# Transformer layers with attention, retention, feed-forward, gated convolution and sparse attention

A Trainium2 kernel in Tile, and a series of changes to it. Each change is traced through the code, then its result is given.

The kernel runs several layers over 512 tokens of width 1024, with matmuls fed by operands split into high and low F32R parts and accumulated in PSUM. `Weights` streams and splits weight blocks ahead of use, `job` queues the large products, and generators on `bg` and `fill` and plain calls on `later` slip attention work between them. `merge` weights three attention groups, transposes them and sums them into `oa`; the sparse attention walks 32 units, with `s_stream` producing softmax pieces that `pT` transposes and `pv` multiplies. `rsqrt` takes a bit-trick guess through three Newton steps that leave a factor of -8192, which `RS` removes. Dependencies are derived from the tiles in the order in which the code names them, and each tag shares a fixed number of slots.

## The inputs

The reference program's inputs, by name, type and shape:

~~~text
x: float32 [1, 512, 1024]
norm1_g: float32 [1, 1024]
w_in: float32 [1, 1024, 12800]
q_norm_g: float32 [1, 12, 128]
k_norm_g: float32 [1, 12, 128]
ret_gn_g: float32 [1, 2048]
ret_gn_b: float32 [1, 2048]
w_proj_a: float32 [1, 512, 1024]
w_proj_b: float32 [1, 2048, 1024]
w_out: float32 [1, 1024, 1024]
norm2_g: float32 [1, 1024]
w_up: float32 [1, 1024, 4096]
w_down: float32 [1, 4096, 1024]
a_norm_2: float32 [1, 1024]
a_w_in_2: float32 [1, 1024, 8192]
a_conv_w_2: float32 [1, 3, 2048]
a_w_out_2: float32 [1, 2048, 1024]
kv_norm_2: float32 [1024]
w_kv_2: float32 [1024, 1536]
cmp_pos_k_2: float32 [32, 64]
cmp_w1_k_2: float32 [2048, 256]
cmp_w2_k_2: float32 [256, 64]
cmp_pos_v_2: float32 [32, 64]
cmp_w1_v_2: float32 [2048, 256]
cmp_w2_v_2: float32 [256, 64]
b_norm_2: float32 [1, 1024]
b_w_in_2: float32 [1, 1024, 2096]
b_w_out_2: float32 [1, 1024, 1024]
final_norm_2: float32 [1024]
~~~

## The kernel

This version passes the check below. Parts that the changes do not touch are left out, as marked.

~~~python
import math
from collections import deque
from contextlib import ExitStack
import numpy as np
import concourse.bass as bass
import concourse.tile as tile
from concourse import mybir
from concourse._compat import with_exitstack
from concourse.masks import make_identity
F32 = mybir.dt.float32
F32R = mybir.dt.float32r
BF16 = mybir.dt.bfloat16
I32 = mybir.dt.int32
AF = mybir.ActivationFunctionType
ALU = mybir.AluOpType
AX = mybir.AxisListType
PSUM = bass.MemoryType.PSUM
DRAM = bass.MemoryType.DRAM
S = 512
D = 1024
NEG = -1e30
EPS = 1e-6
RS = -1.0 / 8192
RATE = (3.2, 1.7, 1.7, 2.0)
import os
VEC = {}
# ... lines 27 to 31 left out
NVEC = sum(v[1] for v in VEC.values())
class Weights:
    def __init__(self, nc, pool, ahead=1, ahead_dma=2):
        self.nc, self.pool = nc, pool
        self.plan, self.raws, self.ready = [], deque(), deque()
        self.n_dma = self.n_split = self.n_out = 0
        self.ahead, self.ahead_dma = ahead, ahead_dma
        self.todo, self.lazy, self.sub = deque(), False, nc.vector
    def raws_in(self, pool, bufs):
        while self.raws:
            self._split()
        self.raw_pool, self.raw_bufs = pool, bufs
    def _dma(self):
# ... lines 45 to 49 left out
        for j in range(0, nk, kt):
            raw = self.raw_pool.tile([128, 1024], F32, tag="raw", name="raw", bufs=self.raw_bufs)
# ... lines 52 to 61 left out
    def _split(self):
# ... lines 63 to 66 left out
        for j, raw in parts:
            wh, wl = (
                self.pool.tile([128, 1024], F32R, tag=t, name=t, bufs=4)[:, :kt * n].rearrange("p (k c) -> p k c", k=kt)
# ... lines 70 to 88 left out
    def step(self, n=1):
        for _ in range(n):
            if self.todo:
                self.todo.popleft()()
    def get(self):
        self.n_out += 1
        self.step(len(self.todo))
        while self.n_dma < min(self.n_out + self.ahead_dma, len(self.plan)):
            self._dma()
        while self.n_split < min(self.n_out + self.ahead, len(self.plan)):
            self._split()
        return self.ready.popleft()
@with_exitstack
def block_kernel(ctx, tc, I, out):
    nc = tc.nc
    V, A, G, PE = nc.vector, nc.scalar, nc.gpsimd, nc.tensor
    P = 128
    cp = ctx.enter_context(tc.tile_pool(name="cp", bufs=1))
    wp = ctx.enter_context(tc.tile_pool(name="wp", bufs=4))
    st = ctx.enter_context(tc.tile_pool(name="st", bufs=4))
    dr = ctx.enter_context(tc.tile_pool(name="dr", bufs=1, space=DRAM))
    psg = ctx.enter_context(tc.tile_pool(name="psg", bufs=4, space=PSUM))
    psa = ctx.enter_context(tc.tile_pool(name="psa", bufs=1, space=PSUM))
    xin = I["x"][0].rearrange("(t p) d -> p t d", p=P)
    vec = cp.tile([P, NVEC], F32, name="vec")
    A.dma_start(out=vec, in_=I["vecs"])
    ident = cp.tile([P, P], F32, name="ident")
    make_identity(nc, ident)
    def vcol(name, a=None, b=None):
        o, n = VEC[name]
        return vec[:, o + (a or 0):o + (n if b is None else b)]
    ws = Weights(nc, wp)
    bg = deque()
    def tick(n=1):
        for _ in range(n):
            while bg:
                try:
                    next(bg[0])
                    break
                except StopIteration:
                    bg.popleft()
    def finish(gen):
        while gen in bg:
            tick()
    def rsqrt(dst, src, n, by=V):
        a = st.tile([P, 24], F32, tag="rs_a", name="rs_a")[:, :n]
        V.tensor_single_scalar(a.bitcast(I32), src.bitcast(I32), 1, op=ALU.logical_shift_right)
        V.tensor_scalar(dst.bitcast(I32), a.bitcast(I32), -1, 0x5F3759DF, op0=ALU.mult, op1=ALU.add)
        for c in (1.0, -2.0, 16.0):
            if n == 1:
                if by is V:
                    V.scalar_tensor_tensor(a, dst, src, dst, op0=ALU.mult, op1=ALU.mult)
                else:
                    by.tensor_scalar(a, dst, src, dst, op0=ALU.mult, op1=ALU.mult)
            else:
                V.tensor_mul(a, dst, dst)
                V.tensor_mul(a, a, src)
            if by is not V:
                by.tensor_scalar(dst, a, -3.0 * c * c, dst, op0=ALU.add, op1=ALU.mult)
            else:
                V.scalar_tensor_tensor(dst, a, -3.0 * c * c, dst, op0=ALU.add, op1=ALU.mult)
    def split_T(dst_h, dst_l, t, src, gain=None):
        for b in range(2):
            ps = psa.tile([P, 4, P], F32, tag="tr", name="tr", bufs=2)
            for k in range(4):
                PE.transpose(ps[:, k], src[:, (4 * b + k) * P:(4 * b + k + 1) * P], ident)
            oh = dst_h[:, 4 * b:4 * b + 4, t * P:(t + 1) * P]
            ol = dst_l[:, 4 * b:4 * b + 4, t * P:(t + 1) * P]
            if gain is None:
                A.activation(oh, ps, AF.Copy)
                V.tensor_sub(ol, ps, oh.bitcast(F32))
            else:
                y = rp.tile([P, 4, P], F32, tag="gx", name="gx", bufs=2)
                g = vcol(gain, 4 * b, 4 * b + 4)
                V.tensor_tensor(y, ps, g[:, :, None].to_broadcast([P, 4, P]), op=ALU.mult)
                A.activation(oh, y, AF.Copy)
                V.tensor_sub(ol, y, oh.bitcast(F32))
    def norm(src, xs, scale=None, by=V):
        v = st.tile([P, 1], F32, tag="msq", name="msq")
        A.activation(xs, src, AF.Square, scale=1.0 if scale is None else scale, accum_out=v)
        V.tensor_scalar(v, v, 1.0 / D, EPS, op0=ALU.mult, op1=ALU.add)
        r = st.tile([P, 1], F32, tag="rstd", name="rstd")
        rsqrt(r, v, 1, by)
        if scale is not None:
            by.tensor_tensor(r, r, scale, op=ALU.mult)
        V.tensor_scalar(xs, src, r, RS, op0=ALU.mult, op1=ALU.mult)
    late = []
    def arrive(t, xs, gain=None):
        x = cur["x"]
        if t < 2:
            late.append(lambda: split_T(*x, t, xs, gain))
        else:
            split_T(*x, t, xs, gain)
    def mm3(ps, lh, ll, rh, rl, start, stop, check=True):
        PE.matmul(ps, lh, rh, start=start, stop=False, skip_group_check=not check)
        PE.matmul(ps, lh, rl, start=False, stop=False, skip_group_check=not check)
        PE.matmul(ps, ll, rh, start=False, stop=stop, skip_group_check=not check)
    def gemm7(op, evac):
        banks = {}
        for name, o, at_ in (("p1", "a11", "g0"), ("p7", "s3", "g1"), ("p4", "a22", "g1"), ("p5", "s1", "os"),
# ... lines 189 to 191 left out
            if new:
                banks[at_] = [psa.tile([P, 512], F32, tag=at_[i], name="g") if at_ == "os" else
                              psg.tile([P, 512], F32, tag="g", name="g") for i in range(2)]
# ... lines 195 to 201 left out
    def st_unit(w, k0, c0, sums):
        d = {f"w{a + 1}{b + 1}": (w, k0 + 512 * a, 4, [(c0 + 512 * b, 512)], None) for a in range(2) for b in range(2)}
        d.update({n: (sums[n], 0, 4, [(0, 512)], None) for n in sums})
        return [d[n] for n in ("w11", "t3", "t4", "t1", "t2", "w21", "w22")]
    def st_sums(w, k0, c0):
        q = {(a, b): w[k0 + 512 * a:k0 + 512 * a + 512, c0 + 512 * b:c0 + 512 * b + 512]
             for a in range(2) for b in range(2)}
        t = {n: dr.tile([512, 512], F32, name=f"{n}_{len(st_names)}") for n in ("t1", "t2", "t3", "t4")}
        st_names.append(0)
        def put(n, src):
            return lambda: G.dma_start(out=t[n], in_=src)
        def add(n, src):
            return lambda: G.dma_start(out=t[n], in_=src, accum_op=ALU.add)
        return t, [put("t1", q[0, 0]), put("t3", q[0, 1]), add("t1", q[0, 1]), add("t3", q[1, 1]),
                   put("t2", t["t1"]), add("t2", q[1, 1]), put("t4", t["t2"]), add("t4", q[1, 0])]
    def operands(make, hold, first, h, r0, r1, scratch):
        def put(name, src):
            if h == 0:
                hold[name] = [make(name, x) for x in "hl"]
            hi, lo = (x[:, 2 * h:2 * h + 2] for x in hold[name])
            A.activation(hi, src, AF.Copy)
            V.tensor_sub(lo, src, hi.bitcast(F32))
# ... lines 224 to 239 left out
        put("s4", s2)
    def acc7(u, first, last, done, before=False):
        res = cur["res"]
        lo, hi = slice(0, 512), slice(512, 1024)
        def add(dst, ps, op=ALU.add):
            V.tensor_tensor(dst, dst, ps, op=op)
        def add_u(i, u):
            add(res[:, 2 + i, hi], u, ALU.subtract)
            add(res[:, 2 + i, lo], u)
            add(res[:, i, hi], u, ALU.subtract)
# ... lines 250 to 273 left out
    def gemm(xs_mode, xk, nu, evac, pace=1, halves=None):
        banks = [psg.tile([P, 512], F32, tag="g", name="g") for _ in range(4)]
# ... lines 276 to 298 left out
    def job(units, fn):
        ws.plan.extend(units)
        jobs.append(fn)
    def U(w, k0, nk, cols, gain=None, per=4):
        return [(w, k0 + 128 * u, min(per, nk), cols, None if gain is None else vcol(gain, u, u + min(per, nk)))
                for u in range(0, nk, per)]
    xp = ctx.enter_context(tc.tile_pool(name="xp", bufs=1))
    def new_x():
        return (xp.tile([P, 8, S], F32R, tag="xh", name="xh"), xp.tile([P, 8, S], F32R, tag="xl", name="xl"))
    cur = {}
    def xk(k):
        return cur["x"][0][:, k], cur["x"][1][:, k]
    fa, fr = ExitStack(), ExitStack()
    rp = fr.enter_context(tc.tile_pool(name="rp", bufs=1))
    ws.raws_in(rp, 4)
    pa = fa.enter_context(tc.tile_pool(name="pa", bufs=1))
    def page(tag, bufs, dt=F32, shape=(P, 4, S)):
        return pa.tile(list(shape), dt, tag=tag, name=tag, bufs=bufs)
    w_in = I["w_in"][0]
    gq = cp.tile([P, 12], F32, name="gq")
    rg2 = cp.tile([P, 32], F32, name="rg2")
# ... lines 320 to 334 left out
    vdram = {g: dr.tile([S, 512], F32, name=f"vdram{g}") for g in (1, 2)}
    sdram = dr.tile([S, 16], F32, name="sdram")
    wdram = dr.tile([S, 8], F32, name="wdram")
    st12 = cp.tile([P, 4, 16], F32, name="st12")
    st0 = cp.tile([P, 4, 8], F32, name="st0")
    w12 = cp.tile([P, 4, 8], F32, name="w12")
    w0 = cp.tile([P, 4, 4], F32, name="w0")
    def qk_block(g, which, col):
        def run():
            raw = page("rk", 2)
            ssq = st.tile([P, 16], F32, tag="ssq", name="ssq")
            at[which, g] = (raw, ssq)
            def evac(t, ps):
                A.activation(raw[:, t], ps, AF.Copy)
                sq = pa.tile([P, 4, P], F32, tag="s2", name="sq", bufs=8)
                A.activation(sq, ps.rearrange("p (h d) -> p h d", h=4), AF.Square)
                V.tensor_reduce(ssq[:, 4 * t:4 * t + 4], sq, axis=AX.X, op=ALU.add)
            gemm(True, xk, 2, evac, 2)
        job(U(w_in, 0, 8, [(col + g * 512, 512)]), run)
    def v_block(g):
        def run():
# ... lines 356 to 358 left out
            def evac(t, ps):
                if g == 0:
                    A.activation(vp_[:, t], ps, AF.Copy)
                else:
                    tmp = pa.tile([P, 512], F32, tag="s2", name="vtmp", bufs=8)
                    A.activation(tmp, ps, AF.Copy)
                    G.dma_start(out=vd[t * P:(t + 1) * P, :], in_=tmp)
# ... lines 366 to 370 left out
    def s2(shape, name, dt=F32):
        return pa.tile(shape, dt, tag="s2", name=name, bufs=8)
    def attn(g):
        tab = pa.tile([P, 4, 256], F32, tag="tab", name="tab", bufs=1)
        n = 256 if g == 0 else 128
        nc.sync.dma_start(out=tab[:, :, :n], in_=I[f"c_alibi{g}"])
        T = {}
        for which in "kq":
            raw, ssq = at.pop((which, g))
            r = st.tile([P, 16], F32, tag="rk16", name="rk16")
# ... lines 381 to 387 left out
            for h in range(4):
                ps = psa.tile([P, 4, P], F32, tag="tr", name="tr", bufs=2)
# ... lines 390 to 404 left out
        for r in range(4):
# ... lines 406 to 414 left out
            for h0 in range(0, 4, hp):
                ps = psa.tile([P, hp, nk * P], F32, tag="s", name="s")
# ... lines 417 to 427 left out
            po = psa.tile([P, 512], F32, tag="o", name="o")
            for kb in range(nk):
                ps = psa.tile([P, 4, P], F32, tag="tr", name="tr", bufs=2)
                for h in range(4):
                    PE.transpose(ps[:, h], sb[h // hp][:, h % hp, kb * P:(kb + 1) * P], ident)
                pt = s2([P, 4, P], "pt")
                V.tensor_copy(pt, ps)
                for h in range(4):
                    PE.matmul(po[:, h * P:(h + 1) * P], pt[:, h], vv[:, k0 // P + kb, h * P:(h + 1) * P],
                              start=kb == 0 and h == 0, stop=kb == nk - 1 and h == 3, skip_group_check=True)
                yield
            A.activation(oo[:, r], po, AF.Copy)
        if g == 2:
            G.dma_start(out=sdram.rearrange("(a r) s -> a r s", r=4), in_=st12)
    def merge():
        sn = cp.tile([P, 4, 16], F32, name="sn")
        G.dma_start(out=sn, in_=sdram.rearrange("(t p) s -> p t s", p=P))
        wn = cp.tile([P, 4, 8], F32, name="wn")
        e = cp.tile([P, 3, 4, 4], F32, name="e3")
        f = cp.tile([P, 4, 4, 4], F32, name="f3")
# ... lines 448 to 463 left out
        G.dma_start(out=wdram.rearrange("(t p) s -> p t s", p=P), in_=wn)
        G.dma_start(out=w12, in_=wdram.rearrange("(a r) s -> a r s", r=4))
        yield
        o0, o1, o2 = (at.pop(("o", g)) for g in range(3))
        oa = page("v", 1)
        oah, oal = page("tk", 2, F32R), page("tk", 2, F32R)
        at["oa"] = (oah, oal)
        for i in range(4):
            a = o0[:, i].rearrange("p (h d) -> p h d", h=4)
            V.tensor_tensor(a, a, w0[:, i, :, None].to_broadcast([P, 4, P]), op=ALU.mult)
            ps = psa.tile([P, 4, P], F32, tag="tr", name="tr", bufs=2)
            for h in range(4):
                PE.transpose(ps[:, h], o0[:, i, h * P:(h + 1) * P], ident)
            A.activation(oa[:, :, i * P:(i + 1) * P], ps, AF.Copy)
            yield
        for r in range(4):
            a = o1[:, r].rearrange("p (h d) -> p h d", h=4)
            V.tensor_tensor(a, a, w12[:, r, 0:4, None].to_broadcast([P, 4, P]), op=ALU.mult)
            for h in range(4):
                b = o2[:, r, h * P:(h + 1) * P]
                A.activation(b, b, AF.Copy, scale=w12[:, r, 4 + h:5 + h])
            V.tensor_tensor(o1[:, r], o1[:, r], o2[:, r], op=ALU.add)
            yield
            ps = psa.tile([P, 4, P], F32, tag="tr", name="tr", bufs=2)
            for h in range(4):
                PE.transpose(ps[:, h], o1[:, r, h * P:(h + 1) * P], ident)
            own = oa.rearrange("p h (a r) -> p r h a", r=4)[:, r]
            V.tensor_tensor(own, ps, own, op=ALU.add)
            yield
        for h in range(4):
            A.activation(oah[:, h], oa[:, h], AF.Copy)
            V.tensor_sub(oal[:, h], oa[:, h], oah[:, h].bitcast(F32))
            yield
    for g in (1, 2, 0):
        qk_block(g, "k", 1536)
        qk_block(g, "q", 0)
        v_block(g)
    def merge_start():
        at["gen"] = merge()
        bg.append(at["gen"])
    job([], merge_start)
    ya = {}
    def gate_a(cb):
        def run():
            y = page("y", 2)
            ya[cb] = y
            gemm(False, xk, 2, lambda i, ps: A.activation(y[:, i], ps, AF.Tanh, scale=0.5), 2)
        job(U(w_in, 0, 8, [(10752 + cb * 512, 512)]), run)
    def proj_a(cb):
        def run():
            finish(at["gen"])
            oah, oal = at["oa"]
            y = ya[cb]
            gemm(False, lambda k: (oah[:, k], oal[:, k]), 1,
                 lambda i, ps: V.scalar_tensor_tensor(y[:, i], y[:, i], 1.0, ps, op0=ALU.add, op1=ALU.mult))
        job(U(I["w_proj_a"][0], 0, 4, [(cb * 512, 512)]), run)
    sums = {}
# ... lines 521 to 526 left out
    def sum_some(n, after):
        if sum_steps:
            tiny = rp.tile([P, 64], F32, tag="tiny", name="tiny", bufs=1)
            guard = G.tensor_copy(tiny[:, 0:1], after[:, 0:1])
            with tc.issue_after(guard.ins):
                for _ in range(min(n, len(sum_steps))):
                    sum_steps.popleft()()
    bacc = rp.tile([P, 8, S], F32, tag="res", name="bacc")
    rt = {}
    def split2(hi, lo, ps):
        A.activation(hi, ps, AF.Copy)
        V.tensor_sub(lo, ps, hi.bitcast(F32))
    def ret_qk(h):
        def run():
            hi, lo = page("rk", 2, F32R), page("rk", 2, F32R)
            rt["qk", h] = (hi, lo)
            gemm(False, xk, 2, lambda i, ps: split2(hi[:, i], lo[:, i], ps))
            sum_some(4, hi[:, 0].bitcast(F32))
        job(U(w_in, 0, 8, [(4608 + h * 256, 256), (5632 + h * 256, 256)]), run)
    def ret_v(h):
        def run():
            hi, lo = page("tk", 2, F32R), page("tk", 2, F32R)
            rt["v", h] = (hi, lo)
            gemm(True, xk, 2, lambda i, ps: split2(hi[:, i], lo[:, i], ps))
            sum_some(4, hi[:, 0].bitcast(F32))
            rt["gen", h] = ret(h)
            bg.append(rt["gen", h])
        job(U(w_in, 0, 8, [(6656 + h * 512, 512)]), run)
    def ret(h):
        qh, ql = rt.pop(("qk", h))
        vh, vl = rt.pop(("v", h))
        dec = pa.tile([P, 4, 256], F32, tag="tab", name="dec", bufs=1).rearrange("p a b -> p (a b)")[:, :512]
# ... lines 559 to 561 left out
        for i in range(4):
            n = S - i * P
            ps = psa.tile([P, 512], F32, tag="s", name="s")[:, :n]
# ... lines 565 to 579 left out
        for t in range(4):
            ps = psa.tile([P, 512], F32, tag="os"[t % 2], name="o")
# ... lines 582 to 584 left out
            bs = st.tile([P, 6], F32, tag="bs", name="bs")
            mv = st.tile([P, 2], F32, tag="mv", name="mv")
            V.bn_stats(bs, ps)
            V.bn_aggr(mv, bs)
            rs = st.tile([P, 1], F32, tag="rs", name="rs")
# ... lines 590 to 603 left out
        for f in range(4):
            ps = psa.tile([P, 4, P], F32, tag="tr", name="tr", bufs=2)
# ... lines 606 to 615 left out
    def ret_g(h):
        def run():
            sg = page("o", 3)
            def evac(i, ps):
                A.activation(sg[:, i], ps, AF.Tanh, scale=0.5)
                V.scalar_tensor_tensor(sg[:, i], sg[:, i], 1.0, ps, op0=ALU.add, op1=ALU.mult)
            gemm(False, xk, 2, evac)
            rt["sg", h] = sg
            sum_some(4, sg[:, 0])
        job(U(w_in, 0, 8, [(8704 + h * 512, 512)]), run)
# ... lines 626 to 659 left out
            def evac(i, ps):
                t = s2([P, 512], "tb")
                A.activation(t, ps, AF.Tanh, scale=0.5)
                blend(1, i, t)
            gemm(False, xk, 2, evac)
        job(U(w_in, 0, 8, [(11776 + cb * 512, 512)]), run)
    def blend(cb, i, t):
        if i == 0:
            ya["hl", cb] = [page(*(("tk", 2), ("o", 3))[cb], F32R) for _ in range(2)]
        hi, lo = ya["hl", cb]
        V.scalar_tensor_tensor(t, t, 1.0, bacc[:, 4 * cb + i], op0=ALU.add, op1=ALU.mult)
        V.tensor_tensor(t, t, ya[cb][:, i], op=ALU.add)
        A.activation(hi[:, i], t, AF.Copy)
        V.tensor_sub(lo[:, i], t, hi[:, i].bitcast(F32))
# ... lines 674 to 676 left out
    def w_out(cb):
        def run():
            if cb == 0:
                cur["res"] = rp.tile([P, 4, D], F32, tag="res", name="res")
                for t in range(4):
                    nc.scalar.dma_start(out=cur["res"][:, t], in_=xin[:, t])
            def evac(t, ps):
                dst = cur["res"][:, t, cb * 512:(cb + 1) * 512]
                V.scalar_tensor_tensor(dst, ps, 0.5, dst, op0=ALU.mult, op1=ALU.add)
                if cb == 1:
                    if t == 0:
                        cur["x"] = new_x()
                    split_T(*cur["x"], t, cur["res"][:, t], "norm2")
            def yk(k):
                hi, lo = ya["hl", k // 4]
                return hi[:, k % 4], lo[:, k % 4]
# ... lines 693 to 698 left out
    def ffn_start():
        fa.close()
        ff["p"] = fb.enter_context(tc.tile_pool(name="pb", bufs=1))
        ff["u"] = fft("u", (P, 2, 512), "u", 1)
        r2 = ff["r2"] = st.tile([P, 4], F32, tag="r2", name="r2")
        for t in range(4):
            v = st.tile([P, 1], F32, tag="msq", name="msq")
# ... lines 706 to 709 left out
    def fft(name, shape, tag, bufs, dt=F32):
        return ff["p"].tile(list(shape), dt, tag=tag, name=name, bufs=bufs)
    job([], ffn_start)
    def operand_tile(pool, bufs):
        return lambda name, x: pool.tile([P, 4, 256], F32R, tag=name + x, name=name,
                                         bufs=bufs if name in ("a11", "s3") else 1)
    def scratch_tile(pool):
        return lambda: pool.tile([P, 2, 256], F32, tag="sT", name="sT", bufs=3)
# ... lines 718 to 735 left out
            def done(t):
                if t == 2:
                    cur["x"] = new_x()
                if t == 2:
                    ff["xs"] = fft("xs", (P, 2, D), "r0", 1)
                xs = ff["xs"][:, t - 2] if t > 1 else fft("xs", (P, D), "r1", 2)
                norm(cur["res"][:, t], xs, ff["r2"][:, t:t + 1], G)
                arrive(t, xs, "anorm")
                V.tensor_scalar(cur["res"][:, t], cur["res"][:, t], ff["r2"][:, t:t + 1], None, op0=ALU.mult)
# ... lines 745 to 755 left out
    hdram = dr.tile([S, D], F32, name="hdram")
    def conv_start():
        fb.close()
        cv["p"] = fc.enter_context(tc.tile_pool(name="pc", bufs=1))
        cv["u"] = cv["p"].tile([P, 2, 512], F32, name="u")
        cv["taps"] = cv["p"].tile([P, 64], F32, name="taps")
        V.tensor_scalar(cv["taps"][:, :48], vcol("conv"), 0.5, None, op0=ALU.mult)
    job([], conv_start)
    a_in, a_out = I["a_w_in_2"][0], I["a_w_out_2"][0]
    def conv_blocks(j):
        def c_run():
            cv["c", j] = cv["p"].tile([P, 4, S], F32, tag="c", name="c", bufs=3)
            gemm(False, xk, 2, lambda i, ps: A.activation(cv["c", j][:, i], ps, AF.Copy),
                 halves="last" if j == 0 else None)
        def u_run():
            c, taps = cv["c", j], cv["taps"]
            def evac(i, ps):
                vp_ = cv["p"].tile([P, S + 64], F32, tag="vp", name="vp", bufs=2)
# ... lines 774 to 781 left out
        def z_run():
            c = cv["c", j]
            def evac(i, ps):
                s = cv["p"].tile([P, S], F32, tag="s", name="s", bufs=2)
                A.activation(s, ps, AF.Tanh, scale=0.5)
                V.scalar_tensor_tensor(s, s, 1.0, ps, op0=ALU.add, op1=ALU.mult)
                G.tensor_mul(c[:, i], c[:, i], s)
            gemm(False, xk, 2, evac)
# ... lines 790 to 793 left out
            def evac(i, ps):
                V.tensor_mul(c[:, i], ps, c[:, i])
                if i % 2:
                    r0 = cv["c", j - j % 2][:, i - 1:i + 1]
                    operands(operand_tile(cv["p"], 1), cv["y", j // 2], j % 2 == 0, i // 2, r0, c[:, i - 1:i + 1],
                             scratch_tile(cv["p"]))
# ... lines 800 to 804 left out
    def conv_out(m):
        def run():
            def done(t):
                if t == 2:
                    cur["x"] = new_x()
                if t % 2 == 0:
                    cv["xs"] = cv["p"].tile([P, 2, D], F32, tag="c", name="xs", bufs=3)
                norm(cur["res"][:, t], cv["xs"][:, t % 2], None, G)
                arrive(t, cv["xs"][:, t % 2])
                nc.scalar.dma_start(out=hdram[t * P:(t + 1) * P, :], in_=cur["res"][:, t])
# ... lines 815 to 821 left out
    def nsa_start():
# ... lines 823 to 825 left out
        ws.raw_pool = n_["p"] = fd.enter_context(tc.tile_pool(name="pd", bufs=1))
        cm = n_["cmask"] = n_["p"].tile([P, 4, 32], F32, name="cmask")
        rp_ = n_["rope"] = n_["p"].tile([P, 4, 32], F32, name="rope")
        mk = n_["mask"] = n_["p"].tile([P, P], BF16, name="mask")
        ib = n_["ib"] = n_["p"].tile([P, P], BF16, name="ib")
# ... lines 831 to 837 left out
        n_["v"] = n_["p"].tile([P, 4, 2, 4, P], F32R, name="v")
        load_w1("k")
    def t8(name, shape, dt=F32):
        return n_["p"].tile(list(shape), dt, tag="t8", name=name, bufs=8)
    def t4(name, shape, dt=F32):
        return n_["p"].tile(list(shape), dt, tag="t4", name=name, bufs=3)
    def sm(name, shape, dt=F32):
        return n_["p"].tile(list(shape), dt, tag="p", name=name, bufs=8)
    def ms(name, shape, dt=F32):
        return n_["p"].tile(list(shape), dt, tag="ms", name=name, bufs=3)
    def load_w1(nm):
        n_["w1", nm] = []
        for o in range(2):
            w = t8("w1", (P, 8, 256))
            n_["w1", nm].append(w)
            nc.sync.dma_start(out=w, in_=I[f"cmp_w1_{nm}_2"][o * D:(o + 1) * D, :].rearrange("(i p) h -> p i h", p=P))
# ... lines 854 to 857 left out
        def evac(i, ps):
            src = ps.rearrange("p (m two) -> p two m", two=2)
            for e in range(2):
                for o in range(2):
                    dst = ev[64 * o:64 * o + 64, i // 2, 2 * (i % 2) + e]
                    (A.copy if o else V.tensor_copy)(dst, src[64 * e:64 * e + 64, o])
        gemm(False, xk, 2, evac, halves="last")
        bg.append(compress())
    def compress():
        ev = n_["ev"]
        kc = n_["kc"] = n_["p"].tile([P, 4, 2, 32], F32R, name="kc")
        vc = n_["vc"] = n_["p"].tile([P, 4, 2, P], F32, name="vc")
        V.memset(kc.bitcast(F32), 0.0)
        G.memset(vc, 0.0)
        for kv, nm in enumerate("kv"):
# ... lines 873 to 877 left out
            ph = psa.tile([P, 2, 124], F32, tag="o", name="ph")
# ... lines 879 to 897 left out
            if kv == 0:
                pk = psa.tile([P, 4, 31], F32, tag="o", name="pk")
# ... lines 900 to 904 left out
            else:
                pv = psa.tile([P, 4, 64], F32, tag="o", name="pv")
# ... lines 907 to 938 left out
    def gates_run():
        ps = psg.tile([P, 512], F32, tag="g", name="pgate")
        for u in range(2):
            w = ws.get()
            for k in range(4):
                xh_, xl_ = xk(4 * u + k)
                mm3(ps, w[k][0][:, :P], w[k][1][:, :P], xh_, xl_, u == 0 and k == 0, u == 1 and k == 3)
        gt = sm("gt", (48, S))
        A.activation(gt, ps[:48], AF.Tanh, scale=0.5)
        def rest():
            pt = psa.tile([P, 4, 48], F32, tag="tr", name="trg", bufs=2)
            for t in range(4):
                PE.transpose(pt[:, t], gt[:, t * P:(t + 1) * P], ident[:48, :48])
            gates = n_["gates"] = n_["p"].tile([P, 4, 48], F32, name="gates")
            V.tensor_scalar(gates, pt, 1.0, None, op0=ALU.add)
            yield
        bg.append(rest())
        bg.append(cmp_all(0))
    def gate3(t, h0, nh, b):
        return n_["gates"][:, t].rearrange("p (h b) -> p h b", b=3)[:, h0:h0 + nh, b]
    def q_split(dst, ps):
        for o in range(2):
            src = ps[64 * o:64 * o + 64]
            A.activation(dst[o][0:64], src, AF.Copy)
            V.tensor_sub(dst[o][64:128], src, dst[o][0:64].bitcast(F32))
    def q_run():
        n_["q", 0] = t8("q0", (P, 4, 512))
        gemm(True, xk, 2, lambda t, ps: A.activation(n_["q", 0][:, t], ps, AF.Copy, scale=0.125), 2)
    def qT(ps, g, pr, ts):
        for i, t in enumerate(ts):
            PE.transpose(ps[:, i], n_["q", g // 2][:, t, (2 * (g % 2) + pr) * P:(2 * (g % 2) + pr + 1) * P], ident)
    def cmp_all(cb):
        if cb == 0:
            n_["pct"] = t8("pct", (P, 4, 4, P))
        done = None
        for t in range(4):
            qu = []
            for gg in range(2):
                pq = psa.tile([P, 2, P], F32, tag="tr", name="trq", bufs=2)
                for pr in range(2):
                    qT(pq[:, pr:pr + 1], 2 * cb + gg, pr, [t])
                qu.append(ms("qu", (P, 4, P), F32R))
                q_split([qu[gg][:, o::2] for o in range(2)], pq)
            yield
            if done:
                yield
                done()
            ps = psg.tile([P, 8, 2, 32], F32, tag="g", name="sc")
            for gg in range(2):
                for h in range(4):
                    PE.matmul(ps[:, 4 * gg + h].rearrange("p j n -> p (j n)"), qu[gg][:, h],
                              n_["kc"][:, 2 * cb + gg].rearrange("p j n -> p (j n)"), start=True, stop=True)
            p = n_["p"].tile([P, 8, 32], F32, tag="pc", name="pc", bufs=1)
            m = st.tile([P, 8], F32, tag="cm", name="cm")
            d = st.tile([P, 8], F32, tag="cd", name="cd")
            V.tensor_tensor(p, ps[:, :, 1], n_["cmask"][:, t, None, :].to_broadcast([P, 8, 32]), op=ALU.add)
            V.tensor_tensor(p, ps[:, :, 0], p, op=ALU.add)
            V.tensor_reduce(m, p, axis=AX.X, op=ALU.max)
            V.tensor_scalar(m, m, -1e29, None, op0=ALU.max)
            V.tensor_tensor(p, p, m[:, :, None].to_broadcast([P, 8, 32]), op=ALU.subtract)
            A.activation(p, p, AF.Exp)
            yield
# ... lines 1001 to 1003 left out
            V.tensor_tensor(d, d, gate3(t, 8 * cb, 8, 0), op=ALU.mult)
            V.tensor_tensor(p, p, d[:, :, None].to_broadcast([P, 8, 32]), op=ALU.mult)
            rope(n_["q", cb][:, t].rearrange("p (h d) -> p h d", h=8), t, 8)
            def done(t=t, p=p):
                pt = psa.tile([P, 2, P], F32, tag="tr", name="trc", bufs=2)
                for gg in range(2):
                    PE.transpose(pt[:, gg], p[:, 4 * gg:4 * gg + 4].rearrange("p h n -> p (h n)"), ident)
                A.copy(n_["pct"][:, t, 2 * cb:2 * cb + 2], pt)
            yield
        done()
    def z_evac(sz, ps):
        A.activation(sz, ps, AF.Tanh, scale=0.5)
        V.scalar_tensor_tensor(sz, sz, 1.0, ps, op0=ALU.add, op1=ALU.mult)
    job(U(w_kv, 0, 8, [(0, 512)], "kvnorm"), kc_run)
# ... lines 1018 to 1021 left out
    def q_fill():
        n_["q", 1] = t8("q1", (P, 4, 512))
        for b in range(2):
            w = ws.get()
            for t in range(4):
                ps = psg.tile([P, 256], F32, tag="g", name="pq")
# ... lines 1028 to 1035 left out
    def z_fill(*bs):
        for b in bs:
            n_["sz", b] = t4("sz", (P, 2, S))
            w = ws.get()
            for f in range(2):
                ps = psg.tile([P, 512], F32, tag="g", name="pz")
# ... lines 1042 to 1049 left out
    def bo_tile(t, cb, w, kk):
        while any((k // 2, t) not in ydone for k in kk):
            yield
        ps = psg.tile([P, 512], F32, tag="g", name="pbo")
        for i, (k, (wh_, wl_)) in enumerate(zip(kk, w)):
            y = n_["y", k // 2][:, :, k % 2, t * P:(t + 1) * P]
            mm3(ps, y[:, 0], y[:, 1], wh_, wl_, i == 0, i == len(kk) - 1)
            if i < len(kk) - 1:
                yield
        dst = cur["res"][:, t, cb * 512:(cb + 1) * 512]
        V.scalar_tensor_tensor(dst, ps, 0.25, dst, op0=ALU.mult, op1=ALU.add)
        yield
    def bo_fill():
        for cb in range(2):
            w = ws.get()
            for t in (3, 2, 1, 0):
                yield from bo_tile(t, cb, w, range(4))
    ydone = set()
    def bo_last():
# ... lines 1069 to 1072 left out
        w6 = [ws.get() for _ in range(2)]
        fg = t8("fg", (P, D))
        nc.scalar.dma_start(out=fg, in_=I["final_norm_2"].partition_broadcast(P))
        yield
        G.tensor_scalar(fg, fg, RS, None, op0=ALU.mult)
        for t in (3, 2, 1, 0):
            o = t4("o", (P, D))
            src = cur["res"][:, t]
            v = st.tile([P, 2], F32, tag="fsq", name="fsq")
            for cb in range(2):
                w, kk = (w4[cb] + w6[cb], range(4, 8)) if t > 1 else (w6[cb], range(6, 8))
                yield from bo_tile(t, cb, w, kk)
                half = slice(cb * 512, cb * 512 + 512)
                A.activation(sm("sq", (P, 512)), src[:, half], AF.Square, accum_out=v[:, cb:cb + 1])
                G.tensor_tensor(o[:, half], src[:, half], fg[:, half], op=ALU.mult)
                if cb == 0:
                    V.tensor_scalar(v[:, 0:1], v[:, 0:1], 1.0 / D, EPS, op0=ALU.mult, op1=ALU.add)
            yield
            V.scalar_tensor_tensor(v[:, 0:1], v[:, 1:2], 1.0 / D, v[:, 0:1], op0=ALU.mult, op1=ALU.add)
            r = st.tile([P, 1], F32, tag="rstd", name="rstd")
            rsqrt(r, v[:, 0:1], 1)
            for cb in range(2):
                half = slice(cb * 512, cb * 512 + 512)
                if t == 0 and cb:
                    V.tensor_scalar(o[:, half], o[:, half], r, None, op0=ALU.mult)
                else:
                    A.activation(o[:, half], o[:, half], AF.Copy, scale=r)
                (nc.sync if t or cb else nc.scalar).dma_start(out=out[0, t * P:(t + 1) * P, half], in_=o[:, half])
    def k_build(g, s):
        if s == 0:
            n_["kh"] = t8("kh", (P, 2, 2, S), F32R)
        kh = n_["kh"]
        k2 = ms("k2", (P, 4, 2, 64))
        G.tensor_copy(k2, n_["kr"][:, :, s, None, g * 64:(g + 1) * 64].to_broadcast([P, 4, 2, 64]))
        ps = psa.tile([P, 4, P], F32, tag="tr", name="trk", bufs=2)
        for t in range(4):
            PE.transpose(ps[:, t], k2[:, t].rearrange("p a b -> p (a b)"), ident)
        ps = ps.rearrange("p t c -> p (t c)")
        A.activation(kh[:, 0, s], ps, AF.Copy)
        V.tensor_sub(kh[:, 1, s], ps, kh[:, 0, s].bitcast(F32))
    def q_build(g, pr):
        if pr == 0:
            n_["qs"] = t8("qs", (P, 4, S), F32R)
        qs = n_["qs"]
        ps = psa.tile([P, 4, P], F32, tag="tr", name="trq", bufs=2)
        qT(ps, g, pr, range(4))
        q_split([qs[:, 2 * pr + o] for o in range(2)], ps.rearrange("p t c -> p (t c)"))
    units = [(g, t, s) for g in range(4) for t in (3, 2, 1, 0) for s in range(2)]
    at_ = {"live": 0}
    later = deque()
    def width(t):
        return 4 >> (0, 1, 2, 2)[t]
    def s_stream():
        for i, (g, t, s) in enumerate(units):
            if t == 3 and s == 0:
                if g == 2:
                    while bg:
# ... lines 1130 to 1138 left out
            m = st.tile([P, 4], F32, tag="am", name="am")
            d = st.tile([P, 4], F32, tag="ad", name="ad")
            pp = at_[i] = []
            for h0 in range(0, 4, hp):
                yield 1
                ps = psg.tile([P, hp, n], F32, tag="g", name="ps")
                p = sm("p", (P, hp, n))
                for h in range(hp):
                    PE.matmul(ps[:, h, t * P:], n_["ib"], n_["mask"], start=h == 0, stop=False, skip_group_check=True)
                    for j in range(2):
                        PE.matmul(ps[:, h], qs[:, h0 + h, t * P:(t + 1) * P], kh[:, j, s, :n], start=False,
                                  stop=j == 1, skip_group_check=True)
                V.tensor_reduce(m[:, h0:h0 + hp], ps, axis=AX.X, op=ALU.max, negate=True)
                for h in range(hp):
                    A.activation(p[:, h], ps[:, h], AF.Exp, bias=m[:, h0 + h:h0 + h + 1],
                                 accum_out=d[:, h0 + h:h0 + h + 1])
                    pp.append(p[:, h])
            def scale(i=i, pp=pp, d=d, g=g, t=t, s=s, n=n):
                at_["scaled"] = i
                V.reciprocal(d, d)
                V.tensor_tensor(d, d, gate3(t, 4 * g, 4, 1 + s), op=ALU.mult)
                for h in range(4):
                    if h == 1:
                        A.activation(pp[h], pp[h], AF.Copy, scale=d[:, h:h + 1])
                    else:
                        G.tensor_tensor(pp[h], pp[h], d[:, h:h + 1].to_broadcast([P, n]), op=ALU.mult)
            later.append(scale)
    steps = [(i, kb) for i, (g, t, s) in enumerate(units) for kb in range(t + 1)]
    def pT(j):
        i, kb = steps[j]
        g, t, s = units[i]
        assert at_["scaled"] >= i
        pp = at_[i]
        tr = psa.tile([P, 4, P], F32, tag="tr", name="trp", bufs=2)
        for h in range(4):
            PE.transpose(tr[:, 2 * (h % 2) + h // 2], pp[h][:, kb * P:(kb + 1) * P], ident)
        ph = n_["p"].tile([P, 4, P], F32R, tag="ph", name="ph", bufs=2)
        pl = n_["p"].tile([P, 4, P], F32R, tag="pl", name="pl", bufs=2)
        A.activation(ph, tr, AF.Copy)
        if kb == t:
            at_["live"] -= 4 // width(t)
        return ph, pl, tr
    def pv(j, ph, pl):
        i, kb = steps[j]
        g, t, s = units[i]
        v = n_["v"]
        if s == 0 and kb == 0:
            n_["po"] = psa.tile([P, 2, 2, P], F32, tag="so"[t % 2], name="po")
        po = n_["po"]
        for c, x in enumerate((ph, pl)):
            PE.matmul(po.rearrange("p a b c -> p (a b c)"), v[:, kb, s, g], x.rearrange("p a b -> p (a b)"),
                      start=s == 0 and kb == 0 and c == 0, stop=s == 1 and kb == t and c == 1, skip_group_check=True)
        if s == 0 and kb == 0:
            for pr in range(2):
                for o in range(2):
                    PE.matmul(po[64 * o:64 * o + 64, o, pr], n_["vc"][:, g, pr, 64 * o:64 * o + 64],
                              n_["pct"][:, t, g], start=False, stop=False, skip_group_check=True)
        if s == 1 and kb == t:
            later.append(lambda: y_1(g, t, po))
    def y_1(g, t, po):
        sl = slice(t * P, (t + 1) * P)
        yh, yl = n_["y", g][:, 0, :, sl], n_["y", g][:, 1, :, sl]
        y = ms("y", (P, 2, P))
        for o in range(2):
# ... lines 1203 to 1209 left out
            def y_3():
                V.tensor_sub(yl, y, yh.bitcast(F32))
                ydone.add((g, t))
            later.append(y_3)
        later.append(y_2)
    def nsa_attn():
# ... lines 1216 to 1221 left out
        def s_next(n):
            for _ in range(n):
                if want[0] is None or at_["live"] + want[0] > 8:
                    return
                at_["live"] += want[0]
                want[0] = next(ss, None)
# ... lines 1228 to 1235 left out
        def deferred():
            for _ in range(len(later)):
                later.popleft()()
        def enter(g):
            while fill:
                more()
            if g == 0:
                fill.append(z_fill(0, 1))
                fill.append(q_fill())
            if g == 1:
                bg.append(cmp_all(1))
                fill.append(z_fill(2, 3))
            if g == 2:
                n_["x2"] = new_x()
                r = cur["res"] = n_["x2"][1].bitcast(F32).rearrange("p k s -> p (k s)").rearrange(
                    "p (t d) -> p t d", t=4)
                for t in range(4):
                    nc.scalar.dma_start(out=r[:, t], in_=hdram[t * P:(t + 1) * P, :])
                fill.append(bo_fill())
            if g == 3:
                fill.append(bo_last())
            if g < 2:
                n_["y", g] = t8("y", (P, 2, 2, S), F32R)
            else:
                n_["y", g] = n_["x2"][0][:, 4 * (g - 2):4 * (g - 1)].rearrange("p (a b) c -> p a b c", a=2)
# ... lines 1261 to 1266 left out
        for j in range(len(steps)):
            if nxt is None:
                nxt = pT(j)
                V.tensor_sub(nxt[1], nxt[2], nxt[0].bitcast(F32))
            cur_ = nxt
            nxt = None
            g = units[steps[j][0]][0]
            if g != g0:
                enter(g)
                g0 = g
            if j + 1 < len(steps):
                nxt = pT(j + 1)
            s_next(2)
# ... lines 1280 to 1287 left out
            pv(j, cur_[0], cur_[1])
        while later:
            deferred()
        while fill:
# ... lines 1292 to 1306 left out
def _constants():
    f = np.float32
    sl = (2.0 ** (-8.0 * np.arange(1, 13, dtype=f) / 12)).astype(f)
    c = {}
    q = np.arange(128)[:, None]
# ... lines 1312 to 1337 left out
_INS = [
# ... lines 1339 to 1341 left out
def _cols(a):
    return np.ascontiguousarray(a).reshape(-1, 128).T
# ... lines 1344 to 1352 left out
def build(nc, arrays):
    I = {n: nc.dram_tensor(f"in_{n}", a.shape, mybir.dt.from_np(a.dtype), kind="ExternalInput").ap()
         for n, a in arrays.items()}
    out = nc.dram_tensor("out_0", (1, S, D), F32, kind="ExternalOutput").ap()
    with tile.TileContext(nc) as tc:
        block_kernel(tc, I, out)
def kernel(**inputs):
    import concourse.bacc as bacc
    from concourse.bass_utils import run_bass_kernel_spmd
    nc = bacc.Bacc("TRN2", target_bir_lowering=False, num_devices=1)
    arrays = _arrays(inputs)
    build(nc, arrays)
    r = run_bass_kernel_spmd(nc, [{f"in_{n}": a for n, a in arrays.items()}], core_ids=[0])
    return r.results[0]["out_0"]
~~~

## The check

Each version is built for the chip and then run in the instruction-level simulator with its race detector on. The run must end, and the outputs must be finite and agree with the reference within bounds. A version can fail by a data race (a PSUM bank conflict among them), a semaphore race, a deadlock, NaN or inf, wrong values, a read of memory that it has not written, or a refusal by the build. The simulator fills memory that was never written with NaN and refuses most reads of bytes that still belong to an earlier tile. Tile gives a tile its slot at its first write; tiles of one tag take their slots in the order in which the code first writes them, while other ready work may be reordered; a deadlock over slots is found when the kernel is built.

## Change 1, to the kernel above

~~~diff
--- before.py
+++ after.py
@@ -136,14 +136,11 @@
         V.tensor_scalar(dst.bitcast(I32), a.bitcast(I32), -1, 0x5F3759DF, op0=ALU.mult, op1=ALU.add)
         for c in (1.0, -2.0, 16.0):
             if n == 1:
-                if by is V:
-                    V.scalar_tensor_tensor(a, dst, src, dst, op0=ALU.mult, op1=ALU.mult)
-                else:
-                    by.tensor_scalar(a, dst, src, dst, op0=ALU.mult, op1=ALU.mult)
+                by.tensor_scalar(a, dst, src, dst, op0=ALU.mult, op1=ALU.mult)
             else:
                 V.tensor_mul(a, dst, dst)
                 V.tensor_mul(a, a, src)
-            if by is not V:
+            if n == 1:
                 by.tensor_scalar(dst, a, -3.0 * c * c, dst, op0=ALU.add, op1=ALU.mult)
             else:
                 V.scalar_tensor_tensor(dst, a, -3.0 * c * c, dst, op0=ALU.add, op1=ALU.mult)
@@ -468,31 +465,27 @@
         oa = page("v", 1)
         oah, oal = page("tk", 2, F32R), page("tk", 2, F32R)
         at["oa"] = (oah, oal)
+        for r in range(4):
+            a = o1[:, r].rearrange("p (h d) -> p h d", h=4)
+            b = o2[:, r].rearrange("p (h d) -> p h d", h=4)
+            V.tensor_tensor(a, a, w12[:, r, 0:4, None].to_broadcast([P, 4, P]), op=ALU.mult)
+            G.tensor_tensor(b, b, w12[:, r, 4:8, None].to_broadcast([P, 4, P]), op=ALU.mult)
+            V.tensor_tensor(a, a, b, op=ALU.add)
+            ps = psa.tile([P, 4, P], F32, tag="tr", name="tr", bufs=2)
+            for h in range(4):
+                PE.transpose(ps[:, h], o1[:, r, h * P:(h + 1) * P], ident)
+            A.activation(oa.rearrange("p h (a r) -> p r h a", r=4)[:, r], ps, AF.Copy)
+            yield
         for i in range(4):
             a = o0[:, i].rearrange("p (h d) -> p h d", h=4)
             V.tensor_tensor(a, a, w0[:, i, :, None].to_broadcast([P, 4, P]), op=ALU.mult)
             ps = psa.tile([P, 4, P], F32, tag="tr", name="tr", bufs=2)
             for h in range(4):
                 PE.transpose(ps[:, h], o0[:, i, h * P:(h + 1) * P], ident)
-            A.activation(oa[:, :, i * P:(i + 1) * P], ps, AF.Copy)
-            yield
-        for r in range(4):
-            a = o1[:, r].rearrange("p (h d) -> p h d", h=4)
-            V.tensor_tensor(a, a, w12[:, r, 0:4, None].to_broadcast([P, 4, P]), op=ALU.mult)
-            for h in range(4):
-                b = o2[:, r, h * P:(h + 1) * P]
-                A.activation(b, b, AF.Copy, scale=w12[:, r, 4 + h:5 + h])
-            V.tensor_tensor(o1[:, r], o1[:, r], o2[:, r], op=ALU.add)
-            yield
-            ps = psa.tile([P, 4, P], F32, tag="tr", name="tr", bufs=2)
-            for h in range(4):
-                PE.transpose(ps[:, h], o1[:, r, h * P:(h + 1) * P], ident)
-            own = oa.rearrange("p h (a r) -> p r h a", r=4)[:, r]
-            V.tensor_tensor(own, ps, own, op=ALU.add)
-            yield
-        for h in range(4):
-            A.activation(oah[:, h], oa[:, h], AF.Copy)
-            V.tensor_sub(oal[:, h], oa[:, h], oah[:, h].bitcast(F32))
+            sl = slice(i * P, (i + 1) * P)
+            V.tensor_tensor(oa[:, :, sl], ps, oa[:, :, sl], op=ALU.add)
+            A.activation(oah[:, :, sl], oa[:, :, sl], AF.Copy)
+            V.tensor_sub(oal[:, :, sl], oa[:, :, sl], oah[:, :, sl].bitcast(F32))
             yield
     for g in (1, 2, 0):
         qk_block(g, "k", 1536)
@@ -981,7 +974,6 @@
                 q_split([qu[gg][:, o::2] for o in range(2)], pq)
             yield
             if done:
-                yield
                 done()
             ps = psg.tile([P, 8, 2, 32], F32, tag="g", name="sc")
             for gg in range(2):
@@ -1093,11 +1085,12 @@
             rsqrt(r, v[:, 0:1], 1)
             for cb in range(2):
                 half = slice(cb * 512, cb * 512 + 512)
-                if t == 0 and cb:
-                    V.tensor_scalar(o[:, half], o[:, half], r, None, op0=ALU.mult)
+                if t > 1:
+                    A.activation(o[:, half], src[:, half], AF.Copy, scale=r)
+                    G.tensor_tensor(o[:, half], o[:, half], fg[:, half], op=ALU.mult)
                 else:
-                    A.activation(o[:, half], o[:, half], AF.Copy, scale=r)
-                (nc.sync if t or cb else nc.scalar).dma_start(out=out[0, t * P:(t + 1) * P, half], in_=o[:, half])
+                    V.scalar_tensor_tensor(o[:, half], src[:, half], r, fg[:, half], op0=ALU.mult, op1=ALU.mult)
+                nc.sync.dma_start(out=out[0, t * P:(t + 1) * P, half], in_=o[:, half])
     def k_build(g, s):
         if s == 0:
             n_["kh"] = t8("kh", (P, 2, 2, S), F32R)
~~~

The change moves n == 1 `rsqrt` steps onto `by.tensor_scalar`, reorders `merge` so that `o1` and `o2` fill `oa` before `o0` is added, drops a `yield` in `cmp_all`, and rewrites the final output scaling. Two things are to be checked: whether every column of `oa` is written before the `o0` loop adds to it, and whether each stored half of `o` carries `fg` and `r` exactly once.

In trip `r` of the first loop `V` scales `o1` by `w12[:, r, 0:4]`, `G` scales `o2` by `w12[:, r, 4:8]`, and `V` adds them. `A` copies the transposed sum into `oa.rearrange("p h (a r) -> p r h a", r=4)[:, r]`, which is columns 4a + r for a = 0 to 127. Four trips write 4 × 128 = 512 columns of each head. The `o0` loop comes after all four, so every `sl` it adds to is written, and the add depends on those copies through `oa`.

In `bo_last` the earlier `G.tensor_tensor` leaves `src` times `fg` in `o`, but both branches start again from `src`. For t > 1, `A` writes `src` times `r` and `G` multiplies by `fg`; otherwise one `V` instruction forms `src`·`r`·`fg`. Each factor enters once.

With n == 1 the `rsqrt` steps still form dst·src·dst and (a − 3c²)·dst. In `cmp_all`, `done()` still precedes the next write of `p`, whose tag `pc` has one slot.

Verdict: it passes the check.

Result: the version passed the check.

## Change 2, to the kernel above

~~~diff
--- before.py
+++ after.py
@@ -468,6 +468,17 @@
         oa = page("v", 1)
         oah, oal = page("tk", 2, F32R), page("tk", 2, F32R)
         at["oa"] = (oah, oal)
+        for r in range(4):
+            a = o1[:, r].rearrange("p (h d) -> p h d", h=4)
+            b = o2[:, r].rearrange("p (h d) -> p h d", h=4)
+            V.tensor_tensor(a, a, w12[:, r, 0:4, None].to_broadcast([P, 4, P]), op=ALU.mult)
+            G.tensor_tensor(b, b, w12[:, r, 4:8, None].to_broadcast([P, 4, P]), op=ALU.mult)
+            V.tensor_tensor(a, a, b, op=ALU.add)
+            ps = psa.tile([P, 4, P], F32, tag="tr", name="tr", bufs=2)
+            for h in range(4):
+                PE.transpose(ps[:, h], o1[:, r, h * P:(h + 1) * P], ident)
+            A.activation(oa.rearrange("p h (a r) -> p r h a", r=4)[:, r], ps, AF.Copy)
+            yield
         for i in range(4):
             a = o0[:, i].rearrange("p (h d) -> p h d", h=4)
             V.tensor_tensor(a, a, w0[:, i, :, None].to_broadcast([P, 4, P]), op=ALU.mult)
~~~

The change inserts into `merge`, ahead of the existing loops, a loop that weights `o1` and `o2`, adds them, and copies the transposed sum into `oa`. Two things are to be checked: whether `o1` and `o2` carry the weights of `w12` exactly once in their last transposes, and whether `oa` ends with each group's contribution counted once.

The inserted loop works in place. Write w1 for `w12[:, r, 0:4]` and w2 for `w12[:, r, 4:8]`. After the loop `o1[:, r]` holds o1·w1 + o2·w2, and `o2[:, r]` holds o2·w2. The older `r` loop still follows: it multiplies `o1[:, r]` by w1 again, scales each `b` of `o2` by w2 again, and adds. Its transposes carry o1·w1² + o2·(w1·w2 + w2²). With w1 = w2 = 1/4 the coefficients are 1/16 and 1/8 where 1/4 and 1/4 belong.

The inserted `A.activation` fills all 512 columns of `oa`, and then `A.activation(oa[:, :, i * P:(i + 1) * P], ps, AF.Copy)` overwrites all of them with `o0`. That first contribution is lost, so nothing is counted twice there. The later `V.tensor_tensor(own, ps, own, op=ALU.add)` adds the doubly weighted sum.

`oa` is therefore wrong for `o1` and `o2`, and `oah` and `oal` carry it through `proj_a` to the output. Every access is ordered and in bounds, so the fault appears as wrong values.

Verdict: it gives wrong values.

Result: the version gave wrong values.

~~~text
output 0 (1, 512, 1024): relative error 1.983e-01 (under 2e-2 is asked for); farthest at (0, 213, 410): 264.4310607910156 for -127.67789459228516
~~~

## Change 3, to the kernel above

~~~diff
--- before.py
+++ after.py
@@ -1118,7 +1118,7 @@
         qT(ps, g, pr, range(4))
         q_split([qs[:, 2 * pr + o] for o in range(2)], ps.rearrange("p t c -> p (t c)"))
     units = [(g, t, s) for g in range(4) for t in (3, 2, 1, 0) for s in range(2)]
-    at_ = {"live": 0}
+    at_, scales = {"live": 0, "j": -3}, {}
     later = deque()
     def width(t):
         return 4 >> (0, 1, 2, 2)[t]
@@ -1153,7 +1153,10 @@
                     A.activation(p[:, h], ps[:, h], AF.Exp, bias=m[:, h0 + h:h0 + h + 1],
                                  accum_out=d[:, h0 + h:h0 + h + 1])
                     pp.append(p[:, h])
-            def scale(i=i, pp=pp, d=d, g=g, t=t, s=s, n=n):
+            def scale(i=i, pp=pp, d=d, g=g, t=t, s=s, n=n, put_off=True):
+                if put_off and at_["j"] + 2 < len(steps) and steps[at_["j"] + 2][0] < i:
+                    later.append(lambda me=scales[i]: me(put_off=False))
+                    return
                 at_["scaled"] = i
                 V.reciprocal(d, d)
                 V.tensor_tensor(d, d, gate3(t, 4 * g, 4, 1 + s), op=ALU.mult)
@@ -1162,6 +1165,7 @@
                         A.activation(pp[h], pp[h], AF.Copy, scale=d[:, h:h + 1])
                     else:
                         G.tensor_tensor(pp[h], pp[h], d[:, h:h + 1].to_broadcast([P, n]), op=ALU.mult)
+            scales[i] = scale
             later.append(scale)
     steps = [(i, kb) for i, (g, t, s) in enumerate(units) for kb in range(t + 1)]
     def pT(j):
@@ -1270,6 +1274,7 @@
                 V.tensor_sub(nxt[1], nxt[2], nxt[0].bitcast(F32))
             cur_ = nxt
             nxt = None
+            at_["j"] = j
             g = units[steps[j][0]][0]
             if g != g0:
                 enter(g)
~~~

The change lets `scale` postpone itself once, re-queuing `scales[i]` through a lambda default on `later` when the step two ahead belongs to an earlier unit. Two things are to be checked: whether a postponed unit's `scale` runs before `pT` transposes its `pp`, and whether the `d` tile of tag `ad` keeps its slot until that postponed `scale` has read it.

`scales[i] = scale` precedes `later.append(scale)`, and `me=scales[i]` is evaluated when the lambda is made, so the lambda holds unit i's own function. A put-off needs `steps[at_["j"] + 2][0] < i`, so unit i's first transpose is `pT(j + 3)` or later, called no earlier than trip j + 2. The next pass of `deferred` runs the lambda, so one pass in each trip puts that call in trip j + 1, before the transpose. Before the loop j is −3 and `steps[-1][0]` is 31, so nothing is put off. A later unit's entry stands behind the lambda or is put off in the same pass, so units scale in order, as `at_["scaled"]` assumes.

Tag `ad` has four slots, so `d` of unit i + 4 needs unit i scaled. Units count 4, 4, 2, 1 pieces at t = 3, 2, 1, 0, and `live` stops at 8. Four unscaled units and one more piece fit only from units like 4: 2 + 2 + 1 + 1 + 1 = 7. Units 3, 4 and 5 fill 8, so 6 and 7 wait for `pT(13)` and use trip 12's `s_next(2)`. Unit 8 starts in trip 13, after `pT(14)` has asserted unit 4 scaled.

Verdict: it passes the check.

Result: the version passed the check.

## Change 4, on top of change 1

~~~diff
--- before.py
+++ after.py
@@ -140,7 +140,7 @@
             else:
                 V.tensor_mul(a, dst, dst)
                 V.tensor_mul(a, a, src)
-            if n == 1:
+            if by is not V:
                 by.tensor_scalar(dst, a, -3.0 * c * c, dst, op0=ALU.add, op1=ALU.mult)
             else:
                 V.scalar_tensor_tensor(dst, a, -3.0 * c * c, dst, op0=ALU.add, op1=ALU.mult)
@@ -1085,12 +1085,11 @@
             rsqrt(r, v[:, 0:1], 1)
             for cb in range(2):
                 half = slice(cb * 512, cb * 512 + 512)
-                if t > 1:
-                    A.activation(o[:, half], src[:, half], AF.Copy, scale=r)
-                    G.tensor_tensor(o[:, half], o[:, half], fg[:, half], op=ALU.mult)
+                if t == 0 and cb:
+                    V.tensor_scalar(o[:, half], o[:, half], r, None, op0=ALU.mult)
                 else:
-                    V.scalar_tensor_tensor(o[:, half], src[:, half], r, fg[:, half], op0=ALU.mult, op1=ALU.mult)
-                nc.sync.dma_start(out=out[0, t * P:(t + 1) * P, half], in_=o[:, half])
+                    A.activation(o[:, half], o[:, half], AF.Copy, scale=r)
+                (nc.sync if t or cb else nc.scalar).dma_start(out=out[0, t * P:(t + 1) * P, half], in_=o[:, half])
     def k_build(g, s):
         if s == 0:
             n_["kh"] = t8("kh", (P, 2, 2, S), F32R)
~~~

The change returns the second `rsqrt` step to `scalar_tensor_tensor` when `by` is `V`, and has `bo_last` scale `o` by `r` in place, with stores again split over two queues. Two things are to be checked: whether `o[:, half]` holds `src` times `fg` when `r` is applied, and whether the two `rsqrt` steps on `V` together form the same iteration on `a` and `dst`.

The loop over `cb` that precedes `rsqrt` still issues `G.tensor_tensor(o[:, half], src[:, half], fg[:, half], op=ALU.mult)` for both halves, after `bo_tile` has added to that half of `src`. The squares go to a separate `sm("sq", (P, 512))` tile, so `o` is not disturbed. Then `A.activation(o[:, half], o[:, half], AF.Copy, scale=r)`, or `V.tensor_scalar` for t = 0 and cb = 1, multiplies by `r` in place. Each half holds `src`·`fg`·`r`, and its store, on either queue, reads the tile after that write.

For this call n is 1 and `by` is `V`. The first step, `by.tensor_scalar(a, dst, src, dst, ...)`, leaves dst·src·dst in `a`. The second, `V.scalar_tensor_tensor(dst, a, -3.0 * c * c, dst, ...)`, forms (a − 3c²)·dst. Writing y for the inverse root, the three values of c give (1 − 3)y = −2y, (4 − 12)(−2y) = 16y and (256 − 768)·16y = −8192y. `fg` was multiplied by `RS` = −1/8192, so the stored value has the right scale.

Verdict: it passes the check.

Result: the version passed the check.

## Change 5, on top of change 4

~~~diff
--- before.py
+++ after.py
@@ -136,7 +136,10 @@
         V.tensor_scalar(dst.bitcast(I32), a.bitcast(I32), -1, 0x5F3759DF, op0=ALU.mult, op1=ALU.add)
         for c in (1.0, -2.0, 16.0):
             if n == 1:
-                by.tensor_scalar(a, dst, src, dst, op0=ALU.mult, op1=ALU.mult)
+                if by is V:
+                    V.scalar_tensor_tensor(a, dst, src, dst, op0=ALU.mult, op1=ALU.mult)
+                else:
+                    by.tensor_scalar(a, dst, src, dst, op0=ALU.mult, op1=ALU.mult)
             else:
                 V.tensor_mul(a, dst, dst)
                 V.tensor_mul(a, a, src)
@@ -1075,12 +1078,10 @@
                 w, kk = (w4[cb] + w6[cb], range(4, 8)) if t > 1 else (w6[cb], range(6, 8))
                 yield from bo_tile(t, cb, w, kk)
                 half = slice(cb * 512, cb * 512 + 512)
-                A.activation(sm("sq", (P, 512)), src[:, half], AF.Square, accum_out=v[:, cb:cb + 1])
-                G.tensor_tensor(o[:, half], src[:, half], fg[:, half], op=ALU.mult)
-                if cb == 0:
-                    V.tensor_scalar(v[:, 0:1], v[:, 0:1], 1.0 / D, EPS, op0=ALU.mult, op1=ALU.add)
-            yield
-            V.scalar_tensor_tensor(v[:, 0:1], v[:, 1:2], 1.0 / D, v[:, 0:1], op0=ALU.mult, op1=ALU.add)
+                A.activation(o[:, half], src[:, half], AF.Square, accum_out=v[:, cb:cb + 1])
+            yield
+            V.tensor_tensor(v[:, 0:1], v[:, 0:1], v[:, 1:2], op=ALU.add)
+            V.tensor_scalar(v[:, 0:1], v[:, 0:1], 1.0 / D, EPS, op0=ALU.mult, op1=ALU.add)
             r = st.tile([P, 1], F32, tag="rstd", name="rstd")
             rsqrt(r, v[:, 0:1], 1)
             for cb in range(2):
~~~

The change restores the engine branch in the first `rsqrt` step and, in `bo_last`, writes the squares into `o`, removes the `G.tensor_tensor` with `fg`, and forms the mean after both halves. Two things are to be checked: whether `v[:, 0:1]` holds the full mean plus `EPS` once when `rsqrt` reads it, and whether `o[:, half]` holds `src` times `fg` when `r` scales it.

For each half, `A.activation(..., AF.Square, accum_out=v[:, cb:cb + 1])` sums 512 squares into its own column of `v`. After both halves `V.tensor_tensor` adds column 1 to column 0, and `V.tensor_scalar` multiplies by 1/D and adds `EPS` once. `rsqrt` therefore reads the full mean plus `EPS`, and its engine branch leaves dst·src·dst in `a`. This place holds.

That same activation names `o[:, half]` as its output, so `o` holds the square of `src`. The removed `G.tensor_tensor` was the line that put `src` times `fg` there, and no line between this and the scaling writes `o` again. `A.activation(o[:, half], o[:, half], AF.Copy, scale=r)`, and `V.tensor_scalar` for t = 0 and cb = 1, then multiply the squares by `r`.

The three steps of `rsqrt` leave `r` at −8192 times the inverse root, and `RS` = −1/8192 is applied in `bo_last` only to `fg`, which no longer reaches `o`. With q the root mean square, each stored element is −8192·src²/q in place of src·gain/q. No element of `out` is then positive, and each is off by a factor of −8192·src/gain.

Verdict: it gives wrong values.

Result: the version gave wrong values.

~~~text
output 0 (1, 512, 1024): relative error 2.438e+08 (under 2e-2 is asked for); farthest at (0, 292, 123): -738780119040.0 for 828.5360107421875
~~~
